# Rescheduling of the pass-B weight loads and hi/lo splits across the end of pass A, with the hand-over of PSUM banks to pass B

A Trainium2 kernel in raw Bass, reviewed for correctness before it was run.

## The reference

~~~python
import jax, jax.numpy as jnp
from jax import lax
import numpy as np
D_MODEL = 1024
BATCH = 1
SEQ = 2048
DEPTH = 1
DEC_BATCH = 1
DEC_SEQ = 64
PAST_LEN = 4096
CHUNK = 64
D_MIX = D_MODEL
ATTN_HEADS = 8
ATTN_KV_HEADS = 2
HEAD_DIM = 64
ATTN_GROUP = ATTN_HEADS // ATTN_KV_HEADS
ATTN_DIM = ATTN_HEADS * HEAD_DIM
KV_DIM = ATTN_KV_HEADS * HEAD_DIM
WINDOW = 128
GLA_HEADS = 4
GLA_DK = 32
GLA_DV = 64
GLA_KDIM = GLA_HEADS * GLA_DK
GLA_VDIM = GLA_HEADS * GLA_DV
GLA_LOWRANK = 16
GLA_TAU = 16.0
CONV_DIM = D_MIX - ATTN_DIM - GLA_VDIM
CONV_WIDTH = 31
NORM_EPS = 1e-6
NEG_INF = -1e30
IN_SPLITS = (ATTN_DIM, KV_DIM, KV_DIM, ATTN_DIM,
             GLA_KDIM, GLA_KDIM, GLA_VDIM, GLA_VDIM, GLA_LOWRANK,
             CONV_DIM, CONV_DIM, CONV_DIM)
IN_COLS = 2832
kernel_name = 'hybrid_streaming_encoder_step'
def rmsnorm(x, g):
    xf = x.astype(jnp.float32)
    xf = xf * lax.rsqrt(jnp.mean(xf * xf, axis=-1, keepdims=True) + NORM_EPS)
    return (xf * g.astype(jnp.float32)).astype(x.dtype)
def layernorm(x, g, b):
    xf = x.astype(jnp.float32)
    mu = jnp.mean(xf, axis=-1, keepdims=True)
    var = jnp.mean(jnp.square(xf - mu), axis=-1, keepdims=True)
    y = (xf - mu) * lax.rsqrt(var + NORM_EPS) * g.astype(jnp.float32) + b.astype(jnp.float32)
    return y.astype(x.dtype)
def alibi_slopes():
    h = jnp.arange(1, ATTN_HEADS + 1, dtype=jnp.float32)
    return jnp.exp2(-8.0 * h / ATTN_HEADS)
def band_attention(q, k_all, v_all, sinks, q_pos0):
    B, L = q.shape[0], q.shape[1]
    C = min(CHUNK, L)
    N = L // C
    band = WINDOW + C
    idx = (jnp.arange(N) * C)[:, None] + jnp.arange(band)[None, :]
    kb = k_all[:, idx].astype(jnp.float32)
    vb = v_all[:, idx].astype(jnp.float32)
    qb = q.astype(jnp.float32).reshape(B, N, C, ATTN_KV_HEADS, ATTN_GROUP, HEAD_DIM)
    q_pos = q_pos0 + jnp.arange(L).reshape(N, C)
    k_pos = q_pos0 - WINDOW + idx
    valid = k_pos >= 0
    s = jnp.einsum('bnqhgd,bnkhd->bnhgqk', qb, kb) * (HEAD_DIM ** -0.5)
    dist = jnp.abs(q_pos[:, :, None] - k_pos[:, None, :]).astype(jnp.float32)
    slopes = alibi_slopes().reshape(ATTN_KV_HEADS, ATTN_GROUP)
    s = s - slopes[None, None, :, :, None, None] * dist[None, :, None, None, :, :]
    s = jnp.where(valid[None, :, None, None, None, :], s, NEG_INF)
    sink = sinks.astype(jnp.float32).reshape(ATTN_KV_HEADS, ATTN_GROUP)[None, None, :, :, None, None]
    m = jnp.maximum(jnp.max(s, axis=-1, keepdims=True), sink)
    p = jnp.exp(s - m)
    w = p / (jnp.sum(p, axis=-1, keepdims=True) + jnp.exp(sink - m))
    o = jnp.einsum('bnhgqk,bnkhd->bnqhgd', w, vb)
    return o.reshape(B, L, ATTN_DIM).astype(q.dtype)
def gla_chunked(q, k, v, log_a, s0):
    B, L, H, _ = q.shape
    DV = v.shape[-1]
    C = min(CHUNK, L)
    N = L // C
    def to_blocks(t):
        return t.astype(jnp.float32).reshape(B, N, C, H, t.shape[-1]).swapaxes(0, 1)
    causal = jnp.tril(jnp.ones((C, C), dtype=bool))
    def step(S, inp):
        qc, kc, vc, gc = inp
        b = jnp.cumsum(gc, axis=1)
        b_last = b[:, -1:]
        q_t = qc * jnp.exp(b)
        k_t = kc * jnp.exp(-b)
        A = jnp.where(causal, jnp.einsum('bthd,bshd->bhts', q_t, k_t), 0.0)
        o = jnp.einsum('bhts,bshv->bthv', A, vc) + jnp.einsum('bthd,bhdv->bthv', q_t, S)
        k_end = kc * jnp.exp(b_last - b)
        S = jnp.exp(b_last[:, 0])[..., None] * S + jnp.einsum('bshd,bshv->bhdv', k_end, vc)
        return S, o
    S, o = lax.scan(step, s0.astype(jnp.float32), (to_blocks(q), to_blocks(k), to_blocks(v), to_blocks(log_a)))
    o = o.swapaxes(0, 1).reshape(B, L, H, DV)
    return o.astype(v.dtype), S
def mixer_layer(x, q_pos0, k_hist, v_hist, gla_s0, conv_hist,
                norm_g, w_in, q_g, k_g, sinks, gla_w_up, gla_b, gla_g,
                conv_w, conv_b, ln_g, ln_b, w_pw, b_pw, w_out):
    B, L, _ = x.shape
    h = rmsnorm(x, norm_g)
    proj = h @ w_in
    offsets = [int(o) for o in np.cumsum(IN_SPLITS)[:-1]]
    aq, ak, av, ag, gq, gk, gv, gg, glr, cv, cgl, cg = jnp.split(proj, offsets, axis=-1)
    q = rmsnorm(aq.reshape(B, L, ATTN_HEADS, HEAD_DIM), q_g)
    k = rmsnorm(ak.reshape(B, L, ATTN_KV_HEADS, HEAD_DIM), k_g)
    v = av.reshape(B, L, ATTN_KV_HEADS, HEAD_DIM)
    k_all = jnp.concatenate([k_hist.astype(k.dtype), k], axis=1)
    v_all = jnp.concatenate([v_hist.astype(v.dtype), v], axis=1)
    y_attn = band_attention(q, k_all, v_all, sinks, q_pos0) * jax.nn.silu(ag)
    new_k = k_all[:, -WINDOW:]
    new_v = v_all[:, -WINDOW:]
    log_a = jax.nn.log_sigmoid((glr @ gla_w_up + gla_b).astype(jnp.float32)) / GLA_TAU
    o, s_fin = gla_chunked(gq.reshape(B, L, GLA_HEADS, GLA_DK) * (GLA_DK ** -0.5),
                           gk.reshape(B, L, GLA_HEADS, GLA_DK),
                           gv.reshape(B, L, GLA_HEADS, GLA_DV),
                           log_a.reshape(B, L, GLA_HEADS, GLA_DK), gla_s0)
    y_gla = rmsnorm(o, gla_g).reshape(B, L, GLA_VDIM) * jax.nn.silu(gg)
    u = cv * jax.nn.sigmoid(cgl)
    u_all = jnp.concatenate([conv_hist.astype(u.dtype), u], axis=1)
    c = lax.conv_general_dilated(u_all, conv_w[:, None, :].astype(u_all.dtype), window_strides=(1,),
                                 padding='VALID', dimension_numbers=('NWC', 'WIO', 'NWC'),
                                 feature_group_count=CONV_DIM) + conv_b
    c = jax.nn.silu(layernorm(c, ln_g, ln_b)) @ w_pw + b_pw
    y_conv = c * jax.nn.silu(cg)
    new_conv = u_all[:, -(CONV_WIDTH - 1):]
    y = jnp.concatenate([y_attn, y_gla.astype(y_attn.dtype), y_conv.astype(y_attn.dtype)], axis=-1) @ w_out
    return x + y.astype(x.dtype), new_k, new_v, s_fin, new_conv
def setup_inputs(seed: int = 0) -> dict:
    key = jax.random.key(seed)
    ks = jax.random.split(key, 24)
    f32 = jnp.float32
    nrm = lambda k, shape, scale: jax.random.normal(k, shape, f32) * scale
    win_rows = min(WINDOW, PAST_LEN)
    return {
        'x_prompt': nrm(ks[0], (BATCH, SEQ, D_MODEL), 1.0),
        'x_sample': nrm(ks[1], (DEC_BATCH, DEC_SEQ, D_MODEL), 1.0),
        'cache_k': nrm(ks[2], (DEPTH, DEC_BATCH, win_rows, ATTN_KV_HEADS, HEAD_DIM), 1.0),
        'cache_v': nrm(ks[3], (DEPTH, DEC_BATCH, win_rows, ATTN_KV_HEADS, HEAD_DIM), 0.5),
        'state_gla': nrm(ks[4], (DEPTH, DEC_BATCH, GLA_HEADS, GLA_DK, GLA_DV), 0.5),
        'state_conv': nrm(ks[5], (DEPTH, DEC_BATCH, CONV_WIDTH - 1, CONV_DIM), 0.5),
        'norm_gain': 1.0 + nrm(ks[6], (DEPTH, D_MODEL), 0.05),
        'w_in': nrm(ks[7], (DEPTH, D_MODEL, IN_COLS), D_MODEL ** -0.5),
        'q_norm_gain': 1.0 + nrm(ks[8], (DEPTH, HEAD_DIM), 0.05),
        'k_norm_gain': 1.0 + nrm(ks[9], (DEPTH, HEAD_DIM), 0.05),
        'attn_sinks': nrm(ks[10], (DEPTH, ATTN_HEADS), 0.5),
        'gla_w_gate_up': nrm(ks[11], (DEPTH, GLA_LOWRANK, GLA_KDIM), GLA_LOWRANK ** -0.5),
        'gla_b_gate': nrm(ks[12], (DEPTH, GLA_KDIM), 0.1),
        'gla_norm_gain': 1.0 + nrm(ks[13], (DEPTH, GLA_DV), 0.05),
        'conv_w': nrm(ks[14], (DEPTH, CONV_WIDTH, CONV_DIM), CONV_WIDTH ** -0.5),
        'conv_b': nrm(ks[15], (DEPTH, CONV_DIM), 0.02),
        'conv_ln_gain': 1.0 + nrm(ks[16], (DEPTH, CONV_DIM), 0.05),
        'conv_ln_bias': nrm(ks[17], (DEPTH, CONV_DIM), 0.02),
        'conv_w_pw': nrm(ks[18], (DEPTH, CONV_DIM, CONV_DIM), CONV_DIM ** -0.5),
        'conv_b_pw': nrm(ks[19], (DEPTH, CONV_DIM), 0.02),
        'w_out': nrm(ks[20], (DEPTH, D_MIX, D_MODEL), D_MIX ** -0.5),
    }
def reference(x_prompt, x_sample, cache_k, cache_v, state_gla, state_conv,
              norm_gain, w_in, q_norm_gain, k_norm_gain, attn_sinks,
              gla_w_gate_up, gla_b_gate, gla_norm_gain,
              conv_w, conv_b, conv_ln_gain, conv_ln_bias, conv_w_pw, conv_b_pw, w_out):
    bp = x_prompt.shape[0]
    zk = jnp.zeros((bp, WINDOW, ATTN_KV_HEADS, HEAD_DIM), x_prompt.dtype)
    zs = jnp.zeros((bp, GLA_HEADS, GLA_DK, GLA_DV), jnp.float32)
    zc = jnp.zeros((bp, CONV_WIDTH - 1, CONV_DIM), x_prompt.dtype)
    yp, ys = x_prompt, x_sample
    pk, pv, ps, pc, sk, sv, ss, sc = [], [], [], [], [], [], [], []
    for l in range(DEPTH):
        params = (norm_gain[l], w_in[l], q_norm_gain[l], k_norm_gain[l], attn_sinks[l],
                  gla_w_gate_up[l], gla_b_gate[l], gla_norm_gain[l],
                  conv_w[l], conv_b[l], conv_ln_gain[l], conv_ln_bias[l], conv_w_pw[l], conv_b_pw[l], w_out[l])
        yp, a, b, c, d = mixer_layer(yp, 0, zk, zk, zs, zc, *params)
        pk.append(a); pv.append(b); ps.append(c); pc.append(d)
        ys, a, b, c, d = mixer_layer(ys, PAST_LEN, cache_k[l], cache_v[l], state_gla[l], state_conv[l], *params)
        sk.append(a); sv.append(b); ss.append(c); sc.append(d)
    return (yp, ys, jnp.stack(pk), jnp.stack(pv), jnp.stack(ps), jnp.stack(pc),
            jnp.stack(sk), jnp.stack(sv), jnp.stack(ss), jnp.stack(sc))
_drawn_inputs = setup_inputs
def setup_inputs(seed=0):
    import zlib
    import numpy as np
    out = dict(_drawn_inputs(seed))
    spreads = {}
    factors = {'q_norm_gain': 23.857,
     'attn_sinks': 57.84,
     'gla_norm_gain': 3.987,
     'conv_b': 8.0,
     'conv_ln_gain': 5.26,
     'conv_ln_bias': 28.061,
     'conv_b_pw': 8.0}
    for name, (base, spread) in spreads.items():
        noise = np.random.default_rng([zlib.crc32(name.encode()), seed]).standard_normal(out[name].shape)
        drawn = base * np.exp(spread * noise) if base else spread * noise
        out[name] = __import__('jax').numpy.asarray(drawn.astype(out[name].dtype))
    for name, factor in factors.items():
        out[name] = (out[name] * factor).astype(out[name].dtype)
    return out
~~~

## The kernel before

This version passed the check below.

Parts that the change does not touch are left out, as marked.

~~~python
from contextlib import ExitStack
import numpy as np
import concourse.bass as bass
from concourse import mybir
ALU = mybir.AluOpType
ACT = mybir.ActivationFunctionType
AX = mybir.AxisListType
F32 = mybir.dt.float32
F32R = mybir.dt.float32r
BF16 = mybir.dt.bfloat16
U16 = mybir.dt.uint16
U32 = mybir.dt.uint32
P = 128
D = 1024
KT = D // P
SEQ = 2048
DEC = 64
CHUNK = 64
TILES = SEQ // P + 1
LAST = TILES - 1
HEADS, KVH, HD = 8, 2, 64
GROUP = HEADS // KVH
GH, GK, GV, LR = 4, 32, 64, 16
CW = 31
HIST = CW - 1
CD = 256
CJ = CD // P
EPS = 1e-6
NEG = -1e30
ATT = HEADS * HD
AQ, AKV, AG = (0, 512), (512, 256), (768, 512)
GQK, GVC, GGC, GLR = (1280, 256), (1536, 256), (1792, 256), (2048, 16)
CV, CGL, CG = (2064, 256), (2320, 256), (2576, 256)
CHUNKS_A = [[AQ], [AKV], [AG]]
CHUNKS_B = [[GLR, GQK], [GVC, GGC], [CV, CGL], [CG]]
WIDTH_A = [sum(w for _, w in c) for c in CHUNKS_A]
WIDTH_B = [sum(w for _, w in c) for c in CHUNKS_B]
B_GLR, B_Q, B_K, B_V, B_GG, B_CV, B_CGL, B_CG = 0, 16, 144, 272, 528, 784, 1040, 1296
B_COLS = sum(WIDTH_B)
STAGES = 4
P_DVE, P_ACT = (0, 1, 2, 4, 6), (3, 5, 7)
INS = ["x_prompt", "x_sample", "cache_k", "cache_v", "state_gla", "state_conv", "norm_gain", "w_in",
       "q_norm_gain", "k_norm_gain", "attn_sinks", "gla_w_gate_up", "gla_b_gate", "gla_norm_gain",
       "conv_w", "conv_b", "conv_ln_gain", "conv_ln_bias", "conv_w_pw", "conv_b_pw", "w_out"]
OUTS = [(1, SEQ, D), (1, DEC, D), (1, 1, P, KVH, HD), (1, 1, P, KVH, HD), (1, 1, GH, GK, GV), (1, 1, HIST, CD),
        (1, 1, P, KVH, HD), (1, 1, P, KVH, HD), (1, 1, GH, GK, GV), (1, 1, HIST, CD)]
class Tile:
# ... lines 48 to 55 left out
    def real(self):
        return not self.fixed or 0 <= self.n < TILES
def need(eng, sem, count):
    if isinstance(count, int) and count <= 0:
# ... lines 60 to 72 left out
W_OUT = KT * sum(WIDTH_B[:3])
W_COLS = W_OUT + 4 * D
def build(nc, ins, consts, outs):
# ... lines 76 to 79 left out
    def sb(name, shape, dt=F32, ctx=es):
        return ctx.enter_context(nc.sbuf_tensor(name, shape, dt))
    def sem(name):
        return es.enter_context(nc.semaphore(name))
    with es:
        whi = sb("whi", [P, W_COLS], F32R)
        wlo = sb("wlo", [P, W_COLS], F32R)
        wraw = sb("wraw", [P, STAGES, 512])
        ident = sb("ident", [P, P])
        gain = sb("gain", [P, KT])
# ... lines 90 to 182 left out
        T = [es.enter_context(nc.psum_tensor(f"T{i}", [P, 512], F32)) for i in range(3)]
        J = [es.enter_context(nc.psum_tensor(f"J{i}", [P, 512], F32)) for i in range(3)]
        S = [es.enter_context(nc.psum_tensor(f"S{i}", [P, 512], F32)) for i in range(2)]
# ... lines 186 to 190 left out
        class Pass:
            def __init__(self, tag, chunks, order):
                self.order = order
                self.pieces = pieces_of(chunks, order)
                self.widths = [sum(w for _, w in c) for c in chunks]
                self.raw = [sem(f"weights_loaded_{tag}{i}") for i in range(2 * STAGES if tag == "a" else STAGES)]
                self.whi = sem(f"weights_hi_{tag}")
                self.wlo = sem(f"weights_lo_{tag}")
# ... lines 199 to 210 left out
                self.y_lo = sem(f"y_lo_{tag}")
                self.out_psum = sem(f"out_psum_{tag}")
                self.out_added = sem(f"out_added_{tag}")
                self.out_stored = [sem(f"out_stored_{tag}{i}") for i in range(2)]
        A, B = Pass("a", CHUNKS_A, (0, 1, 2)), Pass("b", CHUNKS_B, (1, 2, 0, 3))
        first_consts = sem("first_consts")
        consts_a, consts_b, zeros_a, zeros_b = sem("consts_a"), sem("consts_b"), sem("zeros_a"), sem("zeros_b")
        zeros_b1, pool_consts = sem("zeros_b1"), sem("pool_consts")
        v_hi, v_lo = sem("v_hi"), sem("v_lo")
        qkT_psum, qkT_taken = sem("qkT_psum"), sem("qkT_taken")
        gate_psum, gate_tanh, gate_ready = sem("gate_psum"), sem("gate_tanh"), sem("gate_ready")
        s_psum, s_max, s_neg, s_exp = sem("scores_psum"), sem("scores_max"), sem("scores_neg"), sem("scores_exp")
        s_diff, s_esink, s_den, s_rden, p_ready = (sem("sink_diff"), sem("sink_exp"), sem("softmax_den"),
                                                  sem("softmax_rden"), [sem(f"p_ready{i}") for i in range(2)])
        n_step, n_mean, n_rinv, n_hi, n_lo = (sem("qk_norm_step"), sem("qk_mean"), sem("qk_rinv"), sem("qk_hi"),
                                              sem("qk_lo"))
        pt_psum, pt_hi, pt_lo = sem("pT_psum"), sem("pT_hi"), sem("pT_lo")
        o_psum, o_low, o_sum, y_gated = sem("o_psum"), sem("o_low"), sem("o_sum"), sem("y_gated")
        windows_stored = sem("windows_stored")
        c_hi, c_lo, c_psum, c_taken = sem("cache_hi"), sem("cache_lo"), sem("cache_psum"), sem("cache_taken")
        pass_a_done = sem("pass_a_done")
        states_stored, u_stored, dec_ready = sem("states_stored"), sem("u_stored"), sem("dec_ready")
        lr_taken, lr_psum, lr_T = sem("lowrank_taken"), sem("lowrank_psum"), sem("lowrank_T")
        z_psum, z_parts, z_exp, z_ln, la_ready = (sem("gate_logit_psum"), sem("gate_logit_parts"),
                                                 sem("gate_logit_exp"), sem("gate_logit_ln"), sem("log_decay_ready"))
        cum_psum, cum_exp, qk_scaled = sem("decay_sums_psum"), sem("decay_exp"), sem("gla_qk_scaled")
        g_psum, g_T, g_dec = sem("gla_T_psum"), sem("gla_T_taken"), sem("gla_decay")
        a_psum, a_masked, su_psum, go_psum = (sem("gla_scores_psum"), sem("gla_scores_masked"),
                                              sem("gla_state_psum"), sem("gla_o_psum"))
        g_state = sem("gla_state_ready")
        go_sq, go_ss, go_ms, go_r, go_n, go_g = (sem("gla_o_squared"), sem("gla_o_sums"), sem("gla_o_mean"),
                                                sem("gla_o_rinv"), sem("gla_o_normed"), sem("gla_y_ready"))
        th_ready, gates_ready, sg_ready, u_ready = (sem("tanh_ready"), sem("gates_ready"), sem("glu_gate_ready"),
                                                   sem("u_ready"))
        uT_psum, hist_ready, uT_taken, conv_step = (sem("uT_psum"), sem("hist_ready"), sem("uT_taken"),
                                                   sem("conv_step"))
        cT_psum, bn_step, ln_mean, ln_r, cn_ready = (sem("cT_psum"), sem("ln_step"), sem("ln_mean"), sem("ln_rinv"),
                                                    sem("conv_normed"))
        cnT_psum, cl_ready, cth_ready, cs_ready = (sem("cnT_psum"), sem("ln_affine_ready"), sem("conv_tanh"),
                                                  sem("conv_silu"))
        pw_psum, c2_ready, yc_ready, yT_psum = sem("pw_psum"), sem("pw_taken"), sem("conv_y_ready"), sem("yT_psum")
        N_CONSTS_A, N_CONSTS_B = 16 * 6, 16 * (14 + GH)
        B_16, B_17 = 2 * STAGES, 4 * STAGES
        def stage_of(ps, n):
            return n % (2 * STAGES) if ps is A and n < 3 * KT else n % STAGES
        def stage(i):
            return wraw[:, i, :] if i < STAGES else res[(i - STAGES) // 2][:, i % 2 * 512:(i % 2 + 1) * 512]
        def load_weights(eng, ps, first, last):
            for n, (part, k, what, col, width) in list(enumerate(ps.pieces))[first:last]:
                before = [m for m in range(n) if stage_of(ps, m) == stage_of(ps, n)]
                if before:
                    need(eng, ps.wlo, before[-1] + 1)
                rows = slice(k * P, (k + 1) * P)
                dst = stage(stage_of(ps, n))
                if part == "in":
                    at = 0
                    for first, w in what:
                        eng.dma_start(dst[:, at:at + w], io["w_in"][0, rows, first:first + w]).then_inc(
                            ps.raw[stage_of(ps, n)], 16)
                        at += w
                else:
                    r0 = (0 if ps is A else 512) + k * P
                    eng.dma_start(dst, io["w_out"][0, r0:r0 + P, what * 512:(what + 1) * 512]).then_inc(
                        ps.raw[stage_of(ps, n)], 16)
        def raw_counts(ps):
            count, out = [0] * (2 * STAGES), []
            for n, (part, k, what, col, width) in enumerate(ps.pieces):
                count[stage_of(ps, n)] += 16 * (len(what) if part == "in" else 1)
                out.append(count[stage_of(ps, n)])
            return out
        def split_hi(ps, a, b):
            for n, (part, k, what, col, width) in list(enumerate(ps.pieces))[a:b]:
                nc.scalar.wait_ge(ps.raw[stage_of(ps, n)], raw_counts(ps)[n])
                if ps is B and n == 0:
                    nc.scalar.wait_ge(A.projected[2], TILES)
                if ps is B and n == 3 * KT:
                    nc.scalar.wait_ge(windows_stored, 16 * 6)
                if ps is B and part == "out" and k == 0 and what == 0:
                    nc.scalar.wait_ge(A.out_psum, 2 * TILES)
                scale = gain[:, k:k + 1] if part == "in" else 1.0
                nc.scalar.activation(weights(col, width)[0], stage(stage_of(ps, n))[:, 0:width], ACT.Copy,
                                     scale=scale).then_inc(ps.whi, 1)
        def split_lo(ps, a, b):
            for n, (part, k, what, col, width) in list(enumerate(ps.pieces))[a:b]:
                nc.vector.wait_ge(ps.whi, n + 1)
# ... lines 296 to 319 left out
        def store_out(ps, t):
            for h in range(2):
                need(nc.sync, ps.out_added, 2 * t.n + h + 1)
                dst, rows = x_rows(yp, ys, t, slice(h * 512, (h + 1) * 512))
                nc.sync.dma_start(dst, res[t.par][0:rows, h * 512:(h + 1) * 512]).then_inc(
# ... lines 325 to 384 left out
        def add_out(ps, t, h, bank):
# ... lines 386 to 388 left out
            dst = res[t.par][:, h * 512:(h + 1) * 512]
            nc.vector.tensor_tensor(dst, bank[:, :], dst, ALU.add).then_inc(ps.out_added, 1)
        def over_tiles(eng, body, first=3, last=14):
            for c in range(-2, first):
                body(Tile(0, c))
            with eng.Fori(0, (last - first + 1) // 2) as i:
                body(Tile(i, first))
                body(Tile(i, first + 1))
            for c in range(last + 1, TILES + 1):
                body(Tile(0, c))
        def out_bank(t, h):
            return J[h + 1] if t.fixed and t.n == TILES else J[h]
        B0 = Tile(0, 0)
        def when(t, *steps):
# ... lines 403 to 407 left out
        def _(sp):
# ... lines 409 to 424 left out
            def body_a(t):
# ... lines 426 to 433 left out
                if t.fixed and t.n == LAST - 1:
                    sp.wait_ge(A.xn_ready, TILES)
                    for i in range(2):
                        load_x(B, Tile(0, i))
                if t.fixed and t.n == 1:
# ... lines 439 to 452 left out
                    for h in range(GH):
                        sp.dma_start(sts[h * GK:(h + 1) * GK, h * GV:(h + 1) * GV], io["state_gla"][0, 0, h]).then_inc(
                            consts_b, 16)
                for at, first, last in ((LAST - 2, 0, STAGES), (LAST, STAGES, B_16 + STAGES),
                                        (TILES, B_16 + STAGES, B_17 + STAGES)):
                    if t.fixed and t.n == at:
                        load_weights(sp, B, first, last)
# ... lines 460 to 469 left out
            over_tiles(sp, body_a, 3, 12)
            load_weights(sp, B, B_17 + STAGES, 4 * KT)
            sp.wait_ge(pass_a_done, 4)
            sp.wait_ge(windows_stored, 16 * 6)
            load_weights(sp, B, 4 * KT, len(B.pieces))
            for i in range(2):
                sp.wait_ge(A.out_stored[i], 32 * ((TILES + 1 - i) // 2))
            def body_b(t):
                if t.fixed and t.n == -2:
# ... lines 479 to 495 left out
            for i in range(2):
                sp.wait_ge(B.out_stored[i], 32 * ((TILES + 1 - i) // 2))
            sp.wait_ge(states_stored, 16 * 8)
            sp.wait_ge(u_stored, 16 * 2)
# ... lines 500 to 542 left out
        def _(act):
# ... lines 544 to 546 left out
            def body_a(t):
# ... lines 548 to 550 left out
                if t1.real():
                    split_x_hi(A, t1, 1)
                if t.fixed and t.n == TILES:
                    split_x_hi(B, B0, 1)
                if t.fixed and t.n == -1:
# ... lines 556 to 576 left out
                if t.fixed and t.n == 0:
                    split_hi(A, 3 * KT, 3 * KT + STAGES)
                if t.fixed and t.n == LAST:
                    split_hi(B, 0, STAGES)
                if not (t.fixed and t.n == -2):
                    when(t + 2, lambda n: norm_square(A, n))
                if t.fixed and t.n == LAST:
                    nc.scalar.wait_ge(A.xT_psum, 2 * TILES)
                    norm_square(B, B0)
                if t1.real():
# ... lines 587 to 629 left out
                if t.fixed and t.n == LAST:
                    split_hi(B, STAGES, B_16)
                if t1.real():
                    act.wait_ge(A.projected[2], t1.n + 1)
# ... lines 634 to 644 left out
                if t.fixed and t.n == 0:
                    split_hi(A, 3 * KT + STAGES, len(A.pieces))
                if t.fixed and t.n == TILES:
                    split_hi(B, B_16, B_17)
            def y_hi_half(t, g):
                act.wait_ge(y_gated, 2 * t.n + g + 1)
# ... lines 651 to 665 left out
            def body_b(t):
# ... lines 667 to 671 left out
                if t.fixed and t.n == -1:
                    split_hi(B, B_17, 4 * KT)
                if t.real():
                    act.wait_ge(uT_psum, t.n + 1)
# ... lines 676 to 691 left out
                if t.real():
                    if t.fixed and t.n == 0:
                        split_hi(B, 4 * KT + STAGES, len(B.pieces))
                    act.wait_ge(cum_psum, t.n + 1)
                    nc.scalar.activation(ex[:, :, :], S[1][:, :].rearrange("p (a n) -> p a n", n=P),
# ... lines 697 to 722 left out
                if t1.real():
                    if t1.fixed and t1.n == 0:
                        split_hi(B, 4 * KT, 4 * KT + STAGES)
                    act.wait_ge(B.projected[3], t1.n + 1)
                    nc.scalar.activation(braw[t1.par][:, 1296:1552], J[0][:, 0:256], ACT.Copy).then_inc(B.taken[3], 1)
# ... lines 728 to 742 left out
        def _(dve):
# ... lines 744 to 748 left out
            norm_scale(A, Tile(0, 0))
            split_lo(A, 0, KT)
            heads = lambda b: b.rearrange("p (h d) -> p h d", d=HD)
            def y_lo_half(t, g):
                dve.wait_ge(A.y_hi, 2 * t.n + g + 1)
                nc.vector.tensor_tensor(ylo[:, 2 * g:2 * g + 2, :], osum[:, 2 * g:2 * g + 2, :],
                                        f(yhi[:, 2 * g:2 * g + 2, :]), ALU.subtract).then_inc(A.y_lo, 1)
            def body_a(t):
                t1, t2 = t + 1, t + 2
                def scores_max(n):
                    for e in range(2):
                        h = 2 * n + e
                        cols = slice(0, P) if t.fixed and t.n == 0 else slice(0, 2 * P)
                        b0 = 0 if t.par else P
                        nc.vector.tensor_tensor_reduce(
                            out=sc[:, h, cols], in0=S[n % 2][:, e * 256:(e + 1) * 256][:, cols],
                            in1=bias[:, h, b0:b0 + 256][:, cols], scale=1.0, scalar=sinks[:, h:h + 1],
                            op0=ALU.add, op1=ALU.max, accum_out=mx[:, h:h + 1]).then_inc(s_max, 1)
                def scores_neg(n):
                    nc.vector.tensor_scalar(nmx[:, 2 * n:2 * n + 2], mx[:, 2 * n:2 * n + 2], -1.0, None,
                                            ALU.mult).then_inc(s_neg, 1)
                if t.fixed and t.n == LAST:
                    dve.wait_ge(c_hi, 3)
                    for o in range(2):
                        nc.vector.tensor_tensor(ckcat[:, :, o, (1 - o) * HD:(2 - o) * HD],
                                                ckv[:, 0, :].rearrange("p (h d) -> p h d", d=HD),
                                                f(ckcat[:, :, o, o * HD:(o + 1) * HD]), ALU.subtract).then_inc(c_lo, 1)
                    nc.vector.tensor_tensor(vcat[1][:, :, HD:P], ckv[:, 1, :].rearrange("p (h d) -> p h d", d=HD),
                                            f(vcat[1][:, :, 0:HD]), ALU.subtract).then_inc(c_lo, 1)
                if t1.real():
                    split_x_lo(A, t1, 1)
                if t.fixed and t.n == TILES:
                    split_x_lo(B, B0, 1)
                if t.fixed and t.n == -1:
                    split_lo(A, KT, 3 * KT)
                    dve.wait_ge(consts_a, N_CONSTS_A)
                if t.real():
                    dve.wait_ge(v_hi, t.n + 1)
                    nc.vector.tensor_tensor(vcat[t.par][:, :, HD:P], heads(raw[:, 640:768]),
                                            f(vcat[t.par][:, :, 0:HD]), ALU.subtract).then_inc(v_lo, 1)
                if (t + -1).real():
                    y_lo_half(t + -1, 1)
                if t.fixed and t.n == 0:
                    split_lo(A, 3 * KT, 3 * KT + STAGES)
                if t.fixed and t.n == LAST:
                    split_lo(B, 0, STAGES)
                if t.fixed and t.n == TILES:
                    split_lo(B, B_16, B_16 + STAGES)
                if t.real():
                    need(dve, pt_psum, 4 * t.n)
                    dve.wait_ge(s_psum, 4 * t.n + 1)
                    dve.wait_ge(gate_tanh, t.n + 1)
                    nc.vector.scalar_tensor_tensor(gth[:, :], gth[:, :], 1.0, T[2][:, :], ALU.add,
                                                   ALU.mult).then_inc(gate_ready, 1)
                    scores_max(0)
                    dve.wait_ge(s_max, 8 * t.n + 2)
                    dve.wait_ge(s_psum, 4 * t.n + 2)
                    scores_neg(0)
                    scores_max(1)
                    dve.wait_ge(s_max, 8 * t.n + 4)
                    scores_neg(1)
                if not (t.fixed and t.n == -2) and t2.real():
                    dve.wait_ge(A.x_rinv, t2.n + 1)
                    need(dve, s_psum, 4 * t.n + 3)
                    norm_scale(A, t2)
                if t.fixed and t.n == LAST:
                    norm_scale(B, B0)
                if t.real():
                    if not t2.real():
                        dve.wait_ge(s_psum, 4 * t.n + 3)
                    scores_max(2)
                    dve.wait_ge(s_max, 8 * t.n + 6)
                    dve.wait_ge(s_psum, 4 * t.n + 4)
                    scores_neg(2)
                    scores_max(3)
                    dve.wait_ge(s_max, 8 * t.n + 8)
                    scores_neg(3)
                    dve.wait_ge(s_neg, 4 * t.n + 4)
                    nc.vector.tensor_tensor(sdif[:, :], sinks[:, :], nmx[:, :], ALU.add).then_inc(s_diff, 1)
                if t1.real():
                    dve.wait_ge(A.taken[1], t1.n + 1)
                    if t1.fixed and t1.n == LAST:
                        dve.wait_ge(windows_stored, 16 * 4)
                    nc.vector.tensor_tensor(qkn[:, :], raw[:, 0:640], raw[:, 0:640], ALU.mult).then_inc(n_step, 1)
                    dve.wait_ge(n_step, 5 * t1.n + 1)
                    nc.vector.tensor_reduce(qss[:, :], qkn[:, :].rearrange("p (h d) -> p h d", d=HD), AX.X,
                                            ALU.add).then_inc(n_step, 1)
                if t.real():
                    dve.wait_ge(s_exp, 4 * t.n + 4)
                    dve.wait_ge(s_esink, t.n + 1)
                    nc.vector.tensor_tensor(den[:, :], esum[:, :], esink[:, :], ALU.add).then_inc(s_den, 1)
                    dve.wait_ge(s_den, t.n + 1)
                    nc.vector.reciprocal(rden[:, :], den[:, :]).then_inc(s_rden, 1)
                    dve.wait_ge(s_rden, t.n + 1)
                    for h in P_DVE:
                        nc.vector.tensor_scalar(sc[:, h, :], sc[:, h, :], rden[:, h:h + 1], None,
                                                ALU.mult).then_inc(p_ready[0], 1)
                if t.fixed and t.n == LAST:
                    split_lo(B, STAGES, B_16)
                def pT_lo(k):
                    dve.wait_ge(pt_hi, 4 * t.n + k + 1)
                    nc.vector.tensor_tensor(ptlo[:, k % 2, :], T[k % 3][:, :], f(pthi[:, k % 2, :]),
                                            ALU.subtract).then_inc(pt_lo, 1)
                def y_half(g):
                    dve.wait_ge(o_low, 2 * t.n + g + 1)
                    for e in range(2):
                        pick = lambda b: b.rearrange("p (j e n) -> p j e n", e=2, n=P)[:, :, e, :]
                        nc.vector.tensor_tensor(osum[e * HD:(e + 1) * HD, 2 * g:2 * g + 2, :],
                                                pick(S[g][0:HD, :]), pick(olo[:, :]), ALU.add).then_inc(o_sum, 1)
                    dve.wait_ge(o_sum, 4 * t.n + 2 * g + 2)
                    nc.vector.scalar_tensor_tensor(osum[:, 2 * g:2 * g + 2, :], osum[:, 2 * g:2 * g + 2, :], 0.5,
                                                   gth[:, 256 * g:256 * g + 256].rearrange("p (j n) -> p j n", n=P),
                                                   ALU.mult, ALU.mult).then_inc(y_gated, 1)
                if t.real():
                    pT_lo(0)
                    pT_lo(1)
                if t1.real():
                    dve.wait_ge(n_rinv, t1.n + 1)
                    nc.vector.tensor_tensor(heads(qkn[:, :]), heads(raw[:, 0:640]),
                                            qr[:, :].unsqueeze(2).to_broadcast([P, 10, HD]),
                                            ALU.mult).then_inc(n_step, 1)
                    dve.wait_ge(n_step, 5 * t1.n + 3)
                    nc.vector.scalar_tensor_tensor(heads(qkn[:, 0:512]), heads(qkn[:, 0:512]), 1.0,
                                                   qkgain[:, 0, :].unsqueeze(1).to_broadcast([P, HEADS, HD]),
                                                   ALU.mult, ALU.mult).then_inc(n_step, 1)
                    nc.vector.scalar_tensor_tensor(heads(qkn[:, 512:640]), heads(qkn[:, 512:640]), HD ** 0.5,
                                                   qkgain[:, 1, :].unsqueeze(1).to_broadcast([P, KVH, HD]),
                                                   ALU.mult, ALU.mult).then_inc(n_step, 1)
                if (t + -1).real():
                    add_out(A, t + -1, 0, out_bank(t, 0))
                if t1.real():
                    dve.wait_ge(n_hi, 3 * t1.n + 3)
                    nc.vector.tensor_tensor(qcat[:, :, HD:P], heads(qkn[:, 0:512]), f(qcat[:, :, 0:HD]),
                                            ALU.subtract).then_inc(n_lo, 1)
                    for o in range(2):
                        nc.vector.tensor_tensor(kcat[:, :, o, (1 - o) * HD:(2 - o) * HD], heads(qkn[:, 512:640]),
                                                f(kcat[:, :, o, o * HD:(o + 1) * HD]), ALU.subtract).then_inc(n_lo, 1)
                if t.real():
                    y_half(0)
                    pT_lo(2)
                    pT_lo(3)
                when(t + 2, lambda n: split_x_lo(A, n, 0))
                if t.fixed and t.n == LAST:
                    split_x_lo(B, B0, 0)
                if t.fixed and t.n == TILES:
                    split_lo(B, B_16 + STAGES, B_17)
                if (t + -1).real():
                    add_out(A, t + -1, 1, out_bank(t, 1))
                if t.real():
                    y_lo_half(t, 0)
                    y_half(1)
                if t.fixed and t.n == 0:
                    split_lo(A, 3 * KT + STAGES, len(A.pieces))
            over_tiles(dve, body_a)
            dve.sem_inc(pass_a_done, 1)
            dve.wait_ge(pass_a_done, 4)
            def body_b(t):
                t1, p = t + 1, t + -1
                r = braw[t.par]
                st = sts if t.fixed and t.n == LAST else stp
                if t.fixed and t.n == -1:
                    split_lo(B, B_17, 4 * KT)
                if t.fixed and t.n == 0:
                    dve.wait_ge(consts_b, N_CONSTS_B)
                    dve.wait_ge(zeros_b, 4)
                if t.real():
                    dve.wait_ge(z_psum, t.n + 1)
                    nc.vector.tensor_scalar(zm[:, :], S[0][:, 0:P], 0.0, None, ALU.min).then_inc(z_parts, 1)
                    dve.wait_ge(z_parts, 2 * t.n + 1)
                    nc.vector.scalar_tensor_tensor(az[:, :], zm[:, :], 2.0, S[0][:, 0:P], ALU.mult,
                                                   ALU.subtract).then_inc(z_parts, 1)
                def ln_stats(p):
                    dve.wait_ge(cT_psum, p.n + 1)
                    nc.vector.bn_stats(bst[:, :], S[0][:, 256:512]).then_inc(bn_step, 1)
                    dve.wait_ge(bn_step, 2 * p.n + 1)
                def ln_scale(p):
                    dve.wait_ge(ln_r, p.n + 1)
                    nc.vector.tensor_scalar(cn[:, :], S[0][:, 256:512], mv[:, 0:1], rs[:, :], ALU.subtract,
                                            ALU.mult).then_inc(cn_ready, 1)
                if p.real() and t.real():
                    ln_stats(p)
                if t.real():
                    if t.fixed and t.n == LAST:
                        nc.vector.tensor_copy(ub[t.par][:, :, 0:HIST], uh[:, :, :]).then_inc(hist_ready, 1)
                    elif t.fixed and t.n == 0:
                        nc.vector.memset(ub[t.par][:, :, 0:HIST], 0.0).then_inc(hist_ready, 1)
                    else:
                        nc.vector.tensor_copy(ub[t.par][:, :, 0:HIST], ub[1 - t.par][:, :, P:P + HIST]).then_inc(
# ... lines 937 to 962 left out
                if t.fixed and t.n == -1:
                    split_lo(B, 4 * KT, 4 * KT + STAGES)
                if t.fixed and t.n == 0:
                    split_lo(B, 4 * KT + STAGES, len(B.pieces))
                if p.real():
                    dve.wait_ge(cth_ready, p.n + 1)
# ... lines 969 to 1056 left out
        def _(pe):
            pe.wait_ge(first_consts, 32)
            def body_a(t):
# ... lines 1060 to 1062 left out
                if t1.real():
                    need(pe, pt_lo, 4 * t.n)
                    transpose_x(A, t1, 1)
                if t.fixed and t.n == TILES:
                    pe.wait_ge(pt_lo, 4 * TILES)
                    transpose_x(B, B0, 1)
                    pe.wait_ge(A.out_added, 2 * LAST - 1)
                    project(B, B0, 1, J[0])
                if t.real():
# ... lines 1072 to 1087 left out
                if t1.real():
                    need(pe, A.out_added, 2 * t.n - 2)
                    project(A, t1, 0, J[0], 0)
                if t.real():
# ... lines 1092 to 1119 left out
                if t1.real():
                    need(pe, A.out_added, 2 * t.n - 2)
                    project(A, t1, 1, J[1])
                if t.real():
# ... lines 1124 to 1134 left out
                        pe.wait_ge(pt_lo, 4 * t.n + 1)
                    for j in range(GROUP):
                        h = GROUP * g + j
                        e = 1 if h in P_ACT else 0
                        mine = (P_DVE, P_ACT)[e]
                        pe.wait_ge(p_ready[e], len(mine) * t.n + mine.index(h) + 1)
                        last = nc.tensor.transpose(bank[:, j * P:(j + 1) * P],
                                                   sc[:, GROUP * g + j, n * P:(n + 1) * P], ident[:, :])
                    last.then_inc(pt_psum, 1)
                def pv(g):
                    pe.wait_ge(pt_lo, 4 * t.n + 2 * g + 2)
                    if g == 0:
                        pe.wait_ge(v_lo, t.n + 1)
                    for n in range(2):
                        for m, pt in enumerate((pthi, ptlo)):
                            last = nc.tensor.matmul(S[g][:, :], vcat[n][:, g, :], pt[:, n, :],
                                                    start=(n == 0 and m == 0), stop=(n == 1 and m == 1))
                    last.then_inc(o_psum, 1)
                def out(h):
                    if (t + -1).real():
                        if t1.real():
                            pe.wait_ge(A.taken[h], t1.n + 1)
                        elif h == 0 and not t1.real():
                            need(pe, A.out_added, 2 * t.n - 2)
                        output(A, t + -1, h, out_bank(t, h))
                if t.real():
                    pT(0, 0)
                    pT(0, 1)
                out(0)
                if t.real():
                    pv(0)
                    pT(1, 0)
                    pT(1, 1)
                when(t + 2, lambda n: transpose_x(A, n, 0))
                if t.fixed and t.n == LAST:
                    transpose_x(B, B0, 0)
                out(1)
                if t.real():
                    pv(1)
            over_tiles(pe, body_a)
            pe.sem_inc(pass_a_done, 1)
            pe.wait_ge(pass_a_done, 4)
            def body_b(t):
                t1, p = t + 1, t + -1
                r = braw[t.par]
                st = sts if t.fixed and t.n == LAST else stp
                if t.fixed and t.n == 0:
                    pe.wait_ge(consts_b, N_CONSTS_B)
                    pe.wait_ge(zeros_b, 4)
                def conv_T(p):
                    pe.wait_ge(conv_step, 2 * CW * (p.n + 1))
                    pe.wait_ge(a_masked, 2 * (p.n + 1))
                    for j in range(CJ):
                        last = nc.tensor.transpose(S[0][:, (2 + j) * P:(3 + j) * P], acc[:, j, :], ident[:, :])
                    last.then_inc(cT_psum, 1)
                if p.real() and t.real():
                    pe.wait_ge(lr_T, t.n + 1)
                    conv_T(p)
                if t.real():
                    pe.wait_ge(lr_T, t.n + 1)
                    nc.tensor.matmul(S[0][:, 0:P], glrT[:, :], wup[:, :], start=True, stop=True).then_inc(z_psum, 1)
                    pe.wait_ge(u_ready, t.n + 1)
                    need(pe, go_n, 2 * t.n)
                    for j in range(CJ):
                        last = nc.tensor.transpose(T[2][:, j * P:(j + 1) * P], u[:, j * P:(j + 1) * P], ident[:, :])
                    last.then_inc(uT_psum, 1)
                if t1.real():
                    need(pe, B.taken[3], t1.n)
                    if not (t1.fixed and t1.n == 0):
                        project(B, t1, 1, J[0])
                if t.real():
                    pe.wait_ge(la_ready, t.n + 1)
                    need(pe, g_state, t.n)
                    for n in range(4):
                        rows = slice(0, DEC) if n == 2 and t.fixed and t.n == LAST else slice(0, P)
                        last = nc.tensor.matmul(S[1][:, n * P:(n + 1) * P], tri[rows, n, :], zm[rows, :], start=True,
                                                stop=True)
                    last.then_inc(cum_psum, 1)
                if p.real():
                    pe.wait_ge(cn_ready, p.n + 1)
                    for j in range(CJ):
                        last = nc.tensor.transpose(T[1][:, (2 + j) * P:(3 + j) * P], cn[:, j * P:(j + 1) * P],
                                                   ident[:, :])
                    last.then_inc(cnT_psum, 1)
                if t1.real():
                    need(pe, B.out_added, 2 * p.n - 1)
                    project(B, t1, 2, J[1])
                if t.real():
# ... lines 1223 to 1233 left out
                if t1.real():
                    need(pe, B.out_added, 2 * p.n)
                    project(B, t1, 0, J[2])
                if p.real():
# ... lines 1238 to 1278 left out
                def out(h):
                    if p.real():
                        if t1.real():
                            pe.wait_ge(B.taken[2 - 2 * h], t1.n + 1)
                        else:
                            need(pe, B.out_added, 2 * p.n - 1 + h)
                        output(B, p, h, J[1 + h])
                out(0)
# ... lines 1287 to 1317 left out
def kernel(**inputs):
# ... lines 1319 to 1322 left out
    for name in INS:
        a = np.ascontiguousarray(inputs[name])
        arrays[f"in_{name}"] = a
        ins.append(nc.dram_tensor(f"in_{name}", a.shape, mybir.dt.from_np(a.dtype), kind="ExternalInput").ap())
    for n, a in enumerate(shape_constants()):
        a = np.ascontiguousarray(a)
        arrays[f"const_{n}"] = a
        consts.append(nc.dram_tensor(f"const_{n}", a.shape, mybir.dt.from_np(a.dtype), kind="ExternalInput").ap())
    outs = [nc.dram_tensor(f"out_{n}", shape, F32, kind="ExternalOutput").ap() for n, shape in enumerate(OUTS)]
# ... lines 1332 to 1335 left out
~~~

## The change

The change prepares more of pass B's weights while pass A is finishing. `B_17` rises from 16 to 20, so half of a third projection chunk is loaded and split in the drain body of pass A. On the Vector engine the first four low-part splits move behind the score maxima of the last tile, off the softmax's critical path, and the drain body does eight splits before the first output add instead of four. The Tensor engine now waits for all pass-A output adds before it begins pass B.

~~~diff
--- before.py
+++ after.py
@@ -249,9 +249,9 @@
         cnT_psum, cl_ready, cth_ready, cs_ready = (sem("cnT_psum"), sem("ln_affine_ready"), sem("conv_tanh"),
                                                   sem("conv_silu"))
         pw_psum, c2_ready, yc_ready, yT_psum = sem("pw_psum"), sem("pw_taken"), sem("conv_y_ready"), sem("yT_psum")
         N_CONSTS_A, N_CONSTS_B = 16 * 6, 16 * (14 + GH)
-        B_16, B_17 = 2 * STAGES, 4 * STAGES
+        B_16, B_17 = 2 * STAGES, 5 * STAGES
         def stage_of(ps, n):
             return n % (2 * STAGES) if ps is A and n < 3 * KT else n % STAGES
         def stage(i):
             return wraw[:, i, :] if i < STAGES else res[(i - STAGES) // 2][:, i % 2 * 512:(i % 2 + 1) * 512]
@@ -789,12 +789,10 @@
                 if (t + -1).real():
                     y_lo_half(t + -1, 1)
                 if t.fixed and t.n == 0:
                     split_lo(A, 3 * KT, 3 * KT + STAGES)
-                if t.fixed and t.n == LAST:
-                    split_lo(B, 0, STAGES)
                 if t.fixed and t.n == TILES:
-                    split_lo(B, B_16, B_16 + STAGES)
+                    split_lo(B, B_16, B_16 + 2 * STAGES)
                 if t.real():
                     need(dve, pt_psum, 4 * t.n)
                     dve.wait_ge(s_psum, 4 * t.n + 1)
                     dve.wait_ge(gate_tanh, t.n + 1)
@@ -824,8 +822,10 @@
                     dve.wait_ge(s_max, 8 * t.n + 8)
                     scores_neg(3)
                     dve.wait_ge(s_neg, 4 * t.n + 4)
                     nc.vector.tensor_tensor(sdif[:, :], sinks[:, :], nmx[:, :], ALU.add).then_inc(s_diff, 1)
+                if t.fixed and t.n == LAST:
+                    split_lo(B, 0, STAGES)
                 if t1.real():
                     dve.wait_ge(A.taken[1], t1.n + 1)
                     if t1.fixed and t1.n == LAST:
                         dve.wait_ge(windows_stored, 16 * 4)
@@ -890,9 +890,9 @@
                 when(t + 2, lambda n: split_x_lo(A, n, 0))
                 if t.fixed and t.n == LAST:
                     split_x_lo(B, B0, 0)
                 if t.fixed and t.n == TILES:
-                    split_lo(B, B_16 + STAGES, B_17)
+                    split_lo(B, B_16 + 2 * STAGES, B_17)
                 if (t + -1).real():
                     add_out(A, t + -1, 1, out_bank(t, 1))
                 if t.real():
                     y_lo_half(t, 0)
@@ -1173,8 +1173,9 @@
                     pv(1)
             over_tiles(pe, body_a)
             pe.sem_inc(pass_a_done, 1)
             pe.wait_ge(pass_a_done, 4)
+            pe.wait_ge(A.out_added, 2 * TILES)
             def body_b(t):
                 t1, p = t + 1, t + -1
                 r = braw[t.par]
                 st = sts if t.fixed and t.n == LAST else stp
~~~

## The check

The check is the build for the chip, then a run in the instruction-level simulator with its race detector on. The run must end, and the outputs must be finite and agree with the reference within bounds. The ways it can end:

A. it passes
B. a data race: two accesses to the same memory (SBUF, PSUM or DRAM) that nothing orders, a PSUM bank conflict among them
C. a semaphore race: a wait that different increments can meet, or an increment or clear that is not ordered with a wait and can change what the wait sees
D. deadlock or hang: instructions wait on each other for ever, whether the build finds the cycle, the simulator stops, or the run times out
E. NaN or inf turns up in an output or on the way
F. wrong values: finite, but they differ from the reference by more than the check allows
G. a read of memory that was never written or still holds another tile's data, or an access out of bounds
H. the build refuses the kernel: no space, an operand or instruction that the hardware rules do not allow, or a check of the builder such as low-precision accumulation
I. the chip stops the program with an error

## The review, before the run

Numbers: KT=8, STAGES=4, TILES=17, LAST=16. Pass B has 32 "in" pieces in chunk order (1,2,0,3), then the w_out pieces. `B_16`=8, and `B_17` goes from 16 to 20.

**Coverage of pieces.**
- SP loads 0–3, 4–11, 12–23, 24–31, then the rest.
- ACT splits 0–3, 4–7, 8–19, 20–31, then 32 onward.
- DVE splits 0–3, 4–7, 8–15, 16–19, 20–31, then 32 onward.
- All three lists are contiguous and in order, so `wait_ge(ps.whi, n + 1)` and the `ps.wlo` counts still name the right piece.

**Staging buffers.** Load n reuses stage n%4 after `need(eng, ps.wlo, before[-1] + 1)`, which is wlo ≥ n-3. A slot's raw semaphore gets new increments only after its previous piece was consumed. Chunk 0 has two DMAs per piece, and `raw_counts` counts both. Safe.

**Deadlock in body TILES.**
- DVE now needs whi ≥ 16 before `add_out(A, LAST, 0)`. That needs loads 12–15 from SP's TILES body, which need wlo 9–12, given by the same DVE run.
- Loads 16–19 need wlo 13–16, also from that run.
- `split_lo(16, 20)` needs whi 17–20 from ACT's run of 8–19.
- Loads 20–23 need wlo 17–20.
- SP cannot be stuck earlier in TILES on the store of tile LAST. The old code needed SP's TILES loads before the second add, so that store already had to follow them.
- The first add's inputs were likewise already needed before wlo 13–16, which old loads 16–19 waited for.
- PE's output of LAST needs `y_lo_half(LAST, 1)`, issued above the long split, and `out_added` 32, finished in body LAST. No cycle.

**Deadlock in body LAST.**
- `split_lo(B, 0, STAGES)` now follows `sdif`. It needs whi 1–4, which ACT issues near the top of LAST.
- ACT's `split_hi(B, STAGES, B_16)` needs loads 4–7, hence wlo 1–4, hence DVE past `sdif`.
- A cycle would need something DVE waits for before `sdif` (gate tanh, B0's inverse norm, the scores) to come from ACT after that second split.
- `norm_square(B, B0)` precedes it. The exponentials and the sink exponential are awaited only after the moved split. The ACT lines between are not shown, so this is the least proven link, but the order looks right.

**PSUM J[1] and J[2], the real hazard.** The adds of LAST read J[1] and J[2] through `out_bank`. Pass B first writes J[1] in `project(B, t1, 2, J[1])`, whose `need(pe, B.out_added, 2 * p.n - 1)` is negative and so no wait.
- Before, the chunk's last splits (wlo 13–16) came after the first add on DVE, so waiting for chunk 2's low weights ordered the two.
- Now wlo reaches 16 before the add. `dve.sem_inc(pass_a_done, 1)` is not an instruction's completion; the Trainium skill's PSUM page warns that such a sequencer increment can precede the engine's work.
- The added `pe.wait_ge(A.out_added, 2 * TILES)` waits for 34, the exact total, each increment attached to its add. It covers J[1] and J[2].
- J[0] keeps its wait for 31. PE has already issued both outputs, so the new wait cannot hang.

**Weights overwritten early.** Pieces 16–19 now land during the drain. The three first B chunks fill 8·1296 = 10368 columns, exactly `W_OUT`, so w_out of A, still being read, should not be touched. ACT passed `A.projected[2] >= TILES` at n=0, and DVE inherits that through whi. Piece 24, which waits for `windows_stored`, is still split in pass B.

**Remaining order.** Loads 24–27 need wlo 21–24 from DVE in pass B. SP is not among the shown `pass_a_done` incrementers, as before.

**Numerics and shapes.** The arithmetic is the same, and a width of 272 fits a 512-column stage. Nothing is read unwritten.

Least trust: the Vector/Scalar interlock in body LAST, then the J[1] hand-over.

A 0.88, B 0.05, C 0.01, D 0.04, E 0.003, F 0.01, G 0.004, H 0.002, I 0.001

Forecast: A

## The result

The version passed the check.

## An earlier try

An earlier version of this change failed with a data race:

~~~text
PsumBankConflict: PSUM bank conflict (core 0): PE WRITE(J1) and the earlier DVE READ(J1) both use PSUM bank 4, partitions 0-31, and nothing orders them: the earlier instruction is DVE instruction #991 and engine PE is only synchronized with DVE instructions through #990. Two engines may not access one 2048-byte PSUM bank within the same 32-partition quadrant at the same time, reads included and whether or not their bytes overlap (here partitions 0-127 on DVE and 0-127 on PE): the bank is one single-ported RAM per partition and the hardware does not arbitrate. On trn2 the NEFF runs to completion and NRT reports TRAINIUM_NC_ERROR_TYPE_PSUM_COLLISION (NRT_EXEC_COMPLETED_WITH_ERR, code 1004), a colliding read can return corrupted data and a colliding Activation or DVE write is mostly dropped; measured for every pairing of a PE write, an Activation read or write and a DVE read or write in one block, clean across quadrants and across banks. Order the two with a semaphore wait, or put them on different banks. (neuron-cc's scheduler fences such pairs, in a pass concourse does not run; Tile serializes the accesses to each PSUM bank.)
[cut]
~~~

From that version to this one:

~~~diff
--- before.py
+++ after.py
@@ -1168,18 +1168,19 @@
                 when(t + 2, lambda n: transpose_x(A, n, 0))
                 if t.fixed and t.n == LAST:
                     transpose_x(B, B0, 0)
                 out(1)
                 if t.real():
                     pv(1)
             over_tiles(pe, body_a)
             pe.sem_inc(pass_a_done, 1)
             pe.wait_ge(pass_a_done, 4)
+            pe.wait_ge(A.out_added, 2 * TILES)
             def body_b(t):
                 t1, p = t + 1, t + -1
                 r = braw[t.par]
                 st = sts if t.fixed and t.n == LAST else stp
                 if t.fixed and t.n == 0:
                     pe.wait_ge(consts_b, N_CONSTS_B)
                     pe.wait_ge(zeros_b, 4)
                 def conv_T(p):
                     pe.wait_ge(conv_step, 2 * CW * (p.n + 1))
~~~

## Which parts matter

Each of these was run through the same check:

- the change without its part at lines 253 to 253 (from `B_16, B_17 = 2 * STAGES, 4 * STAGES`) of the kernel before: passed the check
- the change without its part at lines 793 to 796 (from `if t.fixed and t.n == LAST:`) of the kernel before: failed with a data race ("RaceCondition: Single-core race (core 0) / READ(wraw) without proper synchronization with prior op WRITE(wraw) that updates weights_loaded_b0 to 48, but this READ only waited on weights_loaded_b0 >= 32. The prior op is SDMA packets on HWDGE queue of SP (qSPDynamicHW) engines 0,1,2,3,4,5,6,7,8,9,10,11,12,13,14,15 (#138 on engine 0). / Prior Instruction I-295 :  SP DMACopy wait:S[weights_lo_b]>=1 out=[dt.float32@wraw_set:[[2048, 128], [1, 256]]] in=[dt.float32@in_w_in_set+1451520:[[2832, 128], [1, 256]]] queue=qSPDynamicHW mode=Copy oob_is_err=True cce_op=")
- the change without its part at lines 1177 to 1177 (from `def body_b(t):`) of the kernel before: failed with a data race ("PsumBankConflict: PSUM bank conflict (core 0): PE WRITE(J1) and the earlier DVE READ(J1) both use PSUM bank 4, partitions 0-31, and nothing orders them: the earlier instruction is DVE instruction #991 and engine PE is only synchronized with DVE instructions through #990. Two engines may not access one 2048-byte PSUM bank within the same 32-partition quadrant at the same time, reads included and whether or not their bytes overlap (here partitions 0-127 on DVE and 0-127 on PE): the bank is one single-ported RAM per partition and the hardware does not arbit")

## Why

**The J[1] hand-over decides this version.** In the drain body of pass A `t.n` is `TILES`, so `out_bank` returns `J[h + 1]`. `add_out(A, t + -1, 0, out_bank(t, 0))` therefore reads J[1] and the second add reads J[2]. Pass B first writes J[1] in `project(B, t1, 2, J[1])` at t = -1. There `p.n` is -2, so `need(pe, B.out_added, 2 * p.n - 1)` asks for -5 and waits for nothing.

Before the change the order came as a by-product. Chunk 2 comes second in B's order (1, 2, 0, 3), so its pieces are 8–15. The Vector engine split 8–11, did the J[1] add, then split 12–15. A Tensor engine that waited for sixteen low splits had also waited past the add.

The change splits 8–15 in one run, `split_lo(B, B_16, B_16 + 2 * STAGES)`, ahead of that add. The sixteenth increment of `B.wlo` now comes before the read of J[1].

The earlier try differs only by the missing wait, and the run with the part at line 1177 left out is the same code. Both failed with PE WRITE(J1) against DVE READ(J1): the read is DVE instruction #991, and PE is synchronized through #990. That fits #990 being the split of piece 15 and #991 the add. The body of `project` and part of `add_out` are left out, so this match is a reading.

The report also shows that `pass_a_done` does not order the add. The Vector engine issues `dve.sem_inc(pass_a_done, 1)` after #991, and PE waits for 4, yet the detector does not count #991 as finished. The increment is not attached to the add.

**Why the new line suffices.** `pe.wait_ge(A.out_added, 2 * TILES)` waits for 34. Each add carries `.then_inc(ps.out_added, 1)`, two per tile over 17 tiles. The J[1] add of the last tile is number 33 and the J[2] add is number 34. A wait for 32 would leave the race; a wait for 35 would never end (neither run).

The wait cannot block its own producers. PE has issued both `output` calls of the last tile in its drain body, and the Vector engine does both adds before it reaches its own wait on `pass_a_done`.

**J[0] and J[2].** J[0] is written earlier, after `pe.wait_ge(A.out_added, 2 * LAST - 1)`. Count 31 is its last add in pass A. J[2] is first written for chunk 0, pieces 16–23. Pieces 20–23 are split in pass B, after both adds, so if `project` waits for all low splits of its chunk, J[2] was ordered even without the new line (not run separately).

**The moved split.** Leaving out lines 793–796 restores the old `split_lo(B, 0, STAGES)` while the new one stays, so pieces 0–3 are split twice. It also restores `split_lo(B, B_16, B_16 + STAGES)` while the second drain split still starts at 16, so pieces 12–15 would not be split at all; the reported race is about pieces 0 and 4. The first pass raises `B.wlo` to 1, which frees stage 0 for piece 4. The tool names that load: it waits `S[weights_lo_b]>=1` and takes the count from 32 to 48. The second read of stage 0 then races with it. This shows that the two halves of the move belong together; it does not show that the move itself is needed.

**The larger `B_17`.** With 16 kept the check passed too. With 20, the three engines still cover the pieces once and in order: the Vector engine 8–15, 16–19, then 20–31; ACT 8–19, then 20–31; SP through 23, then 24–31.

**Not settled.** No run had both old drain splits with the larger `B_17` (the run without lines 793–796 had the first of them, and failed on stage 0), or the new drain splits with the old `B_17` and without the new wait. What the schedule gains in time is not shown.

## On a chip

The pass shows ordering and values in the simulator only. The Trainium skill's page "VectorE: DVE Perf Modes" reports a trn2 deadlock from high-rate semaphore increments, and this kernel attaches an increment to nearly every Vector and Scalar instruction shown; no run above tests that, nor the timing the new order is meant to improve.

## The review in hindsight

The forecast was right, and the deciding step was "Now wlo reaches 16 before the add", together with the remark that `dve.sem_inc(pass_a_done, 1)` is not a completion. The earlier try bears out both: PE was synchronized through #990, and the read of J1 was #991. Counting 34 as the exact total, with each increment attached to its add, closed the place.

One imprecision is that the heading names J[1] and J[2] as one hazard, though the argument under it follows J[1]. The review's own chunk order and coverage list separate them: chunk 0 is pieces 16–23, and 20–23 are split after both adds. J[2] therefore seems to keep an order of its own through the low splits, while only J[1] lost it. The printed tool message names only J1, though it is cut.

The place given least trust, the Vector and Scalar interlock in body LAST, held. It rested partly on lines left out, so caution there was fair.

## What to carry to other kernels

When work is moved ahead of a PSUM read, list every later access to that bank by another engine, reads included, and ask which increment orders it; the order may have been a by-product of the work that moved. A phase-end `sem_inc` that is not attached to the reading instruction did not count as that order here. Wait on the reader's own semaphore at its exact count. When a split that frees a staging buffer is moved, remove the old copy in the same edit, because the first run of it already releases the buffer.
